# A change to a kernel

A Trainium2 kernel in raw Bass. Each change is traced through the code before it is run; then its result is given, and at the end why.

## The inputs

From the reference program:

~~~python
D_MODEL = 1024
BATCH = 1
SEQ = 256
DEPTH = 2
HEAD_DIM = 64
ROPE_THETA = 10000.0
A_Q_HEADS = 8
A_KV_HEADS = 2
A_WINDOW = 128
A_BLOCK = 128
B_Q_HEADS = 8
B_Q_RANK = 256
B_IDX_HEADS = 8
B_IDX_DIM = HEAD_DIM
B_TOPK_MAX = 256
B_QBLOCK = 128
C_HEADS = 16
C_BLOCK = 256
C_TOPK = 3
C_QCHUNK = 16
D_FF = 4 * D_MODEL
N_EVEN = (DEPTH + 1) // 2
N_ODD = DEPTH // 2
DN_ALPHA = (2 * DEPTH) ** 0.25
DN_BETA = (8 * DEPTH) ** -0.25
LN_EPS = 1e-5
RMS_EPS = 1e-6
AB_WIDTHS = (A_Q_HEADS * HEAD_DIM, A_KV_HEADS * HEAD_DIM, A_KV_HEADS * HEAD_DIM,
             B_Q_RANK, HEAD_DIM, HEAD_DIM, B_IDX_DIM, B_IDX_HEADS)
AB_IN_WIDTH = sum(AB_WIDTHS)
AB_MIX_WIDTH = (A_Q_HEADS + B_Q_HEADS) * HEAD_DIM
C_WIDTH = C_HEADS * HEAD_DIM
GRID_W = 64
NUM_MIXERS = 2
MIX_WIDTH = D_MODEL
A_HEADS = MIX_WIDTH // HEAD_DIM
A_WIN_ROWS = 8
A_WIN_COLS = 16
B_Q_HEADS_2 = MIX_WIDTH // HEAD_DIM
B_KV_HEADS = 4
B_QBLK = 128
ROPE_SECTION = HEAD_DIM // 2
PLE_DIM = 256
NORM_EPS = 1e-6
def setup_inputs(seed=0):
    out = dict(first_inputs(seed))
    for name, value in second_inputs(seed + 1).items():
        if name != "x":
            out[name + "_2"] = value
    return out
def setup_inputs(seed=0):
    import zlib
    import numpy as np
    out = dict(_drawn_inputs(seed))
    spreads = {}
    factors = {'ab_q_norm': 8.0,
     'ab_sinks': 8.0,
     'norm_g_2': 3.835,
     'a_rpb_2': 6.535,
     'b_q_norm_2': 8.0,
     'b_k_norm_2': 8.0,
     'ple_norm_g_2': 4.694}
    for name, (base, spread) in spreads.items():
        noise = np.random.default_rng([zlib.crc32(name.encode()), seed]).standard_normal(out[name].shape)
        drawn = base * np.exp(spread * noise) if base else spread * noise
        out[name] = __import__('jax').numpy.asarray(drawn.astype(out[name].dtype))
    for name, factor in factors.items():
        out[name] = (out[name] * factor).astype(out[name].dtype)
    return out
~~~

## The kernel

This version passes the check below. Parts that the changes do not touch are left out, as marked.

~~~python
from contextlib import ExitStack
import numpy as np
import concourse.bass as bass
from concourse import mybir
F32 = mybir.dt.float32
F32R = mybir.dt.float32r
BF16 = mybir.dt.bfloat16
I32 = mybir.dt.int32
U32 = mybir.dt.uint32
ALU = mybir.AluOpType
ACT = mybir.ActivationFunctionType
AX = mybir.AxisListType.X
P = 128
S = 256
T = S // P
D = 1024
KD = D // P
HD = 64
# ... lines 19 to 22 left out
RMS_EPS = 1e-6
# ... lines 24 to 26 left out
GRID = 64
# ... lines 28 to 39 left out
PAIRS_HELD = 3
# ... lines 41 to 80 left out
def make_plan(R):
    plan, tiles = [], []
    count = {"split": 0, "ada": 0, "sums": 0, "product": 0, "job": 0, "rows": 0, "cut": 0, "pair": 0, "index": 0, "gated": 0, "ssq": 0, "high": 0, "x": 0, "half": 0}
# ... lines 84 to 92 left out
    def rows():
        return tick("rows")
    def add(kind, **k):
        plan.append({"kind": kind, **k})
        return plan[-1]
# ... lines 98 to 109 left out
    def job(kind, pairs=None, **k):
        return add(kind, banks=banks(pairs), job=tick("job"), **k)
    def linear(w, c0, width, kc, lhs, end, between=None):
        return linears([(w, c0, width, kc, lhs, end)], between)[0]
    def opened(w, c0, width, kc, lhs, end, pairs=None):
# ... lines 115 to 128 left out
    def evicted(*items):
        return [(b, used + 1) for it in items for b, used in it["banks"]]
# ... lines 131 to 151 left out
    def split_rows(src, chunks, dst, wait, affine=None, halves=(0, 1), turned=None, after=None, pairs=None):
        for half in halves:
# ... lines 154 to 177 left out
        it = job("gate_row", pairs, s=s, how=how, after=value)
        summed[2] = it["job"]
        return it
    def turn(cols, slots, after, wait=0, shared=0, bank=7, engine="act"):
        return add("turn", cols=cols, slots=slots, after=after, wait=wait, shared=shared, engine=engine, banks=banks((bank,)), job=tick("job"))
# ... lines 183 to 189 left out
    def attention(spec):
# ... lines 191 to 193 left out
        def scores(p, turned, pairs=(2, 3)):
            mode, two = spec[2 * p][0], [i[1:] for i in spec[2 * p:2 * p + 2]]
# ... lines 196 to 198 left out
        def values(p, after=()):
# ... lines 200 to 205 left out
    def ada_tiles(n, bank=None):
# ... lines 207 to 230 left out
        it = add("columns", s=s, part=part, how=how, after=value, banks=bk[:1], job=tick("job"))
# ... lines 232 to 234 left out
    def mlp(layer, end):
# ... lines 236 to 241 left out
        def up(g, ada=()):
            for j in range(2):
                bk = banks()
                for h in range(2):
                    c0 = g * 1024 + j * 512 + h * 256
# ... lines 247 to 282 left out
        it = add("ln", s=s)
# ... lines 284 to 298 left out
    early = [job("turn_early", (4 + 2 * half, 5 + 2 * half), src="x", a=4 * half, n=4, dst="ht", wait=0,
# ... lines 300 to 332 left out
    scores, probs, values = attention([("window", h // 2, h % 2, 4 + h // 4, 640 + HD * (h // 4), h) for h in range(8)]
                                      + [("sparse", 8 + h // 2, h % 2, 6, 1088, 8 + h) for h in range(8)])
# ... lines 335 to 392 left out
    scores, probs, values = attention([("causal", h // 2, h % 2, 8 + h // 2, 2048 + HD * h, h) for h in range(16)])
# ... lines 394 to 397 left out
    def turn_pair(p, items, wait):
        turned[p] = turn([P * p, D + P * p], (p, 8 + p), evicted(*items), wait)
    pair[0] = 0
    q[0](0)
    q0 = q[0](1)
# ... lines 403 to 416 left out
    q1 = q[1](1)
# ... lines 418 to 454 left out
    def out_rows(i, steps, col):
# ... lines 456 to 469 left out
        for n in range(2):
            linear(R["ple_w_proj_2"][i], n * 512, 512, 2, "plt", ("tok", n * 512, 0.5, 512))
# ... lines 472 to 481 left out
    q, k, v = ([opened(w, c0 + j * 512, 512, KD, "ht", ("tok", c0 + j * 512, (0, 0), 512), None if j == 0 and c0 < 2 * D else (0, 1))
                for j in range(2)] for c0 in (0, D, 2 * D))
    g = [opened(w, 3 * D + j * 512, 512, KD, "ht", ("silu", 3 * D + j * 512, (0, 1), 512, j), (0, 1)) for j in range(2)]
    scores, probs, values = attention([("near", h // 2, h % 2, 8 + h // 2, 2048 + HD * h, h) for h in range(16)])
# ... lines 486 to 488 left out
    q0 = q[0](1)
# ... lines 490 to 493 left out
    bias_rows = count["rows"]
    v[0](0)
    turn_pair(0, (q0, k0), bias_rows)
    v0 = v[0](1)
    scores(0, [turned[0]])
    turn_pair(1, (q0, k0), bias_rows)
    q[1](0)
    scores(1, [turned[1]]), probs(0)
    turn_pair(2, (q0, k0), bias_rows)
    q1 = q[1](1)
    scores(2, [turned[2]]), values(0, (v0,)), probs(1)
    turn_pair(3, (q0, k0), bias_rows)
# ... lines 506 to 511 left out
    turn_pair(4, (q1, k1), bias_rows)
    v1 = v[1](1)
    scores(4, [turned[4]])
    turn_pair(5, (q1, k1), bias_rows)
    g[0](0)
    scores(5, [turned[5]]), probs(4)
    turn_pair(6, (q1, k1), bias_rows)
    g[0](1)
    scores(6, [turned[6]]), values(4, (v1,)), probs(5)
    turn_pair(7, (q1, k1), bias_rows)
# ... lines 522 to 529 left out
        y[1](0)
        split(1)
    out_rows(0, after_near, 3 * D)
    w = R["b_w_in_2"][0]
    def second_half():
        x_rows(VEC_B["norm_g"] + KD, 1)
# ... lines 536 to 550 stand in the diff
        turned[p] = turned[p + 1] = turn([P * p, P * (p + 1)], (p, p + 1), evicted(q0 if first else q1), q0_rows if first else q1_rows,
# ... lines 552 to 561 stand in the diff
    g[1](1)
    scores(2, [turned[2]]), values(0, (kv,)), probs(1)
    turn_two(4)
    scores(3, []), values(1), probs(2)
    turn_two(6)
    scores(4, [turned[4]]), values(2), probs(3)
# ... lines 568 to 578 left out
    add("final", ssq=count["ssq"], rows=tick("rows", 2))
    ordered = [i for i in plan if i["kind"] not in ("ada_sum", "ada_product", "ada_rows", "affine", "columns")]
    for it, after in zip(ordered, ordered[1:]):
# ... lines 582 to 584 left out
    assert count["ada"] == 12 * N_SUB
    split = [t for t in tiles if t["kind"] == "split"]
# ... lines 587 to 595 left out
    for t in order:
        slot = min(range(RAW_SLOTS), key=lambda i: (held[i]["turn"] if held[i] else -1, i))
        filled[slot] += 1
        t["slot"], t["full"], t["old"] = slot, 16 * filled[slot], held[slot]
        held[slot] = t
    return plan, order, split, [t for t in tiles if t["kind"] == "sums"], [t for t in tiles if t["kind"] == "product"]
def block_kernel(nc, R, out, toeplitz):
    plan, order, split, sum_tiles, product_tiles = make_plan(R)
    p_after = [2 * (max(i["g"] for i in plan if i["kind"] == "probs" and i["mode"] == mode) + 1) for mode in ("near", "full")]
    with ExitStack() as ctx:
        def sb(name, shape, dt=F32):
            return ctx.enter_context(nc.sbuf_tensor(name, shape, dt))
        def sem(name):
            return ctx.enter_context(nc.semaphore(name))
        x = sb("x", [P, T, D])
        u = sb("u", [P, T, D])
# ... lines 612 to 615 left out
        tok = sb("tok", [P, T, 4 * D])
        qkt = sb("qkt", [P, 16, S])
        near_bias = sb("near_bias", [P, 16, 6 * GRID])
        raw = sb("raw", [P, RAW_SLOTS, TILE])
        w_hi = sb("w_hi", [P, HIGH_SLOTS, TILE], F32R)
        full = sb("full", [P, 4, 512])
        probs = sb("probs", [P, 2, 2, T, S])
# ... lines 623 to 635 left out
        gain = sb("gain", [P, 2, HD])
# ... lines 637 to 640 left out
        small = sb("small", [P, 3, 16])
        bits = sb("bits", [P, 16], U32)
        rstd = sb("rstd", [P, 16])
        sinks = sb("sinks", [P, 2, 8])
        nmx = sb("nmx", [P, PAIRS_HELD, T, 2])
# ... lines 646 to 651 left out
        smask = sb("smask", [P, T, S], BF16)
        def over(owner, offset, name, shape, dt=F32):
            return nc.alloc_sbuf_tensor_at(name, shape, dt, offset=nc.lookup_mloc(owner).addr + offset)
        w_lo = over(raw, 0, "w_lo", [P, RAW_SLOTS, TILE], F32R)
        hid_hi = over(tok, 0, "hid_hi", [P, 2, KD, S], F32R)
        hid_lo = over(tok, 2 * KD * S * 4, "hid_lo", [P, 2, KD, S], F32R)
        g_row = over(near_bias, 0, "g_row", [P, D])
        b_row = over(near_bias, 4 * D, "b_row", [P, D])
        ada_sum = over(near_bias, 12 * D, "ada_sum", [P, 3, D])
        late_sum = over(qkt, 0, "late_sum", [P, 2, D])
        gate_row = over(near_bias, 8 * D, "gate_row", [P, D])
        score = over(plt_hi, 0, "score", [P, T, S])
        near_rev = over(qkt, 0, "near_rev", [P, 48, GRID])
        rpb_rows = over(qkt, 12 * D, "rpb_rows", [16, 7, 128])
        rpb_in_rows = over(probs_t, 0, "rpb_in_rows", [16, 7, 31])
        vec_rows = over(qkt, 4 * D, "vec_rows", [P, 2, P])
        early_consts = over(qkt, 8 * D, "early_consts", [P, N_CONST - N_KEPT])
        ax = over(near_bias, 8 * D, "ax", [P, 2, 2, T, HD])
# ... lines 670 to 675 stand in the diff
        assert nc.lookup_mloc(near_bias).dims[1] >= 24 * D
        bank = [ctx.enter_context(nc.psum_tensor(f"bank{b}", [P, 512], F32)) for b in range(8)]
        raw_in = [sem(f"raw_in{i}") for i in range(RAW_SLOTS)]
        const_in = sem("const_in")
        vec_in = sem("vec_in")
        x_in = sem("x_in")
# ... lines 682 to 691 left out
        low_done = sem("low_done")
        tile_done = sem("tile_done")
        half_done = sem("half_done")
        sums_done = sem("sums_done")
        product_done = sem("product_done")
        job_done = sem("job_done")
# ... lines 698 to 704 stand in the diff
        affine_ready = sem("affine_ready")
        resid_done = sem("resid_done")
        first_rows = sem("first_rows")
        x_ready = sem("x_ready")
        rms_ready = sem("rms_ready")
        ssq_ready = sem("ssq_ready")
# ... lines 711 to 725 left out
        pool_step = sem("pool_step")
# ... lines 727 to 739 left out
        def source(it, t, c):
            if it["src"] == "cq":
                return tok[:, t, 768 + c * P:768 + (c + 1) * P]
            if it["src"][0] == "p":
                return p_rows[:, t, c * P:(c + 1) * P]
            return sources[it["src"]][:, t, c * P:(c + 1) * P]
        def sums_of(it):
            return (late_sum if (it["s"], it["part"]) in LATE else ada_sum)[:, it["part"], :]
        def came(engine, it, t):
            if t == 0:
                engine.wait_ge(half_done, it["half"])
            else:
                engine.wait_ge(tile_done, it["tile"] + 1)
        def rope_products(ops, q, ta, tb, nh, cos, sin, groups, half):
            heads_of = "p (h d) -> p h d"
            ops.tensor_tensor(ta.rearrange(heads_of, h=nh), q, cos.unsqueeze(1).broadcast_to([P, nh, HD]),
                              ALU.mult)
            for a in range(2):
                qv = q.rearrange("p h (g a d) -> p h g a d", g=groups, a=2)[:, :, :, 1 - a, :]
                tv = tb.rearrange("p (h g a d) -> p h g a d", h=nh, g=groups, a=2)[:, :, :, a, :]
                sv = sin.rearrange("p (g a d) -> p g a d", g=groups, a=2)[:, :, a, :].unsqueeze(1).broadcast_to([P, nh, groups, half])
# ... lines 761 to 765 left out
        def parts(it):
            return (plt_hi, plt_lo) if it["dst"] == "plt" else (ht_hi, ht_lo)
        def head_cols(mode, t):
            return P * (t + 1) if mode in ("causal", "window", "sparse", "index") else S
# ... lines 770 to 776 left out
        def _(sp):
# ... lines 778 to 789 left out
            for r, t in enumerate(order):
# ... lines 791 to 800 left out
                dst = raw_tile(t).rearrange("p (k n) -> p k n", k=t["kc"])
                sp.dma_start(dst, t["view"]).then_inc(raw_in[t["slot"]], 16)
# ... lines 803 to 807 left out
        def _(pool):
            norms = [i for i in plan if i["kind"] == "ln"]
            tables = [i["rows"] for i in plan if i["kind"] == "bias_table"]
            def bias_rows():
# ... lines 812 to 818 left out
                for half in range(2):
                    pool.dma_start(toeplitz[half, :, :, :], rpb_rows[:, 1 - half:7 - half, :]).then_inc(pad_out, 16)
                pool.wait_ge(pad_out, 32)
                for i, part in enumerate((1, 0)):
                    if i:
                        pool.wait_ge(rows_ready, tables[0])
                    for half in range(2):
                        pool.dma_start(
                            near_rev[half * GRID:(half + 1) * GRID, :, :],
                            bass.AP(toeplitz, ((half * 2 + part) * 48) * 128 + 1, [[1, GRID], [128, 48], [1, GRID]]),
                        ).then_inc(bias_in[part], 16)
            pool.dma_start(sinks[:, 0, :], R["ab_sinks"][0].partition_broadcast(P)).then_inc(misc_in, 16)
            pool.dma_start(gain[:, 0, :], R["b_q_norm_2"][0].partition_broadcast(P)).then_inc(misc_in, 16)
            pool.dma_start(gain[:, 1, :], R["b_k_norm_2"][0].partition_broadcast(P)).then_inc(misc_in, 16)
            for s in range(N_SUB):
# ... lines 834 to 837 left out
                pool.dma_start(gate_row[:, :], R["ada_b"][s // 2, s % 2, 2 * D:3 * D].partition_broadcast(P)).then_inc(gate_in, 16)
# ... lines 839 to 845 left out
                    nc.gpsimd.tensor_tensor(x[:, t, :], u[:, t, :], g_row[:, :], ALU.mult).then_inc(pool_step, 1)
                    pool_steps[0] += 1
                    pool.wait_ge(pool_step, pool_steps[0])
                    nc.gpsimd.tensor_tensor(x[:, t, :], x[:, t, :], b_row[:, :], ALU.add).then_inc(resid_done, 1)
            for i in range(2):
                pool.wait_ge(probs_turned, p_after[i])
# ... lines 852 to 866 stand in the diff
            steps = [0]
            def link(ins):
                steps[0] += 1
                ins.then_inc(act_step, 1)
                act.wait_ge(act_step, steps[0])
            highs = [0]
# ... lines 873 to 876 left out
            def high_part(n):
                t = split[n]
                act.wait_ge(raw_in[t["slot"]], t["full"])
# ... lines 880 to 882 left out
            def squares(t, n):
                nc.scalar.activation(junk[:, :], x[:, t, n * 512:(n + 1) * 512], ACT.Square,
# ... lines 885 to 889 left out
            nc.scalar.activation(cs[:, 1, :], vec[:, VEC_A["c"]:VEC_A["c"] + KD], ACT.Tanh, scale=0.5).then_inc(tanh_ready, 1)
# ... lines 891 to 893 left out
            for it in plan:
# ... lines 895 to 899 left out
                elif kind == "low_rank":
                    for b, used in it["after"]:
                        act.wait_ge(bank_free[b], used)
                    for t in range(T):
                        nc.scalar.activation(junk[:, 0:256], tok[:, t, 768:1024], ACT.Square, accum_out=ssq[:, t, 0:1]).then_inc(ssq_ready, 1)
                        squared[0] += 1
                        act.wait_ge(ssq_ready, squared[0])
                elif kind == "turn_split":
# ... lines 908 to 915 left out
                    for c in range(m):
                        dst, ps = full[:, b % 4, c * S:(c + 1) * S], bank[b][:, c * S:(c + 1) * S]
                        k = it["a"] + c
                        if it["affine"] is None:
                            ins = nc.scalar.activation(dst, ps, ACT.Copy)
                        elif it["affine"][0] == "affine":
                            ins = nc.scalar.activation(dst, ps, ACT.Identity, scale=aff[:, it["affine"][1], 0, k:k + 1],
                                                       bias=aff[:, it["affine"][1], 1, k:k + 1])
                        else:
                            v = N_VEC_A + it["affine"][1] + k
                            ins = nc.scalar.activation(dst, ps, ACT.Copy, scale=vec[:, v:v + 1])
                    ins.then_inc(bank_free[b], 1)
                    act.wait_ge(bank_free[b], used + 1)
                    nc.scalar.activation(hi, full[:, b % 4, 0:m * S].rearrange("p (c s) -> p c s", c=m), ACT.Copy)\
# ... lines 930 to 942 left out
                elif kind in ("tokens", "hidden"):
# ... lines 944 to 948 left out
                    if end == "hidden":
# ... lines 950 to 953 left out
                        link(nc.scalar.activation(full[:, b, :], bank[b][:, :], ACT.Relu))
                        nc.scalar.activation(full[:, b, :], full[:, b, :], ACT.Square).then_inc(bank_free[b], 1)
                        act.wait_ge(bank_free[b], used + 1)
                        nc.scalar.activation(hid_hi[:, it["buf"], it["c0"]:it["c0"] + 2, :],
                                             full[:, b, :].rearrange("p (c s) -> p c s", c=2), ACT.Copy).then_inc(high_copied, 1)
                    elif end[0] in ("tok", "silu"):
                        c0, scale, width = end[1:4]
                        if isinstance(scale, tuple):
                            act.wait_ge(rms_ready, scale[0] + 1)
                        for t, (b, used) in enumerate(it["banks"]):
                            came(act, it, t)
                            value = rms[:, scale[0], scale[1], t:t + 1] if isinstance(scale, tuple) else scale
                            ins = nc.scalar.activation(tok[:, t, c0:c0 + width], bank[b][:, 0:width], ACT.Copy, scale=value)
# ... lines 967 to 972 stand in the diff
                            squares(t, end[1])
                    elif end[0] == "ple":
                        act.wait_ge(rms_ready, end[2] + 1)
                        for t, (b, used) in enumerate(it["banks"]):
                            came(act, it, t)
                            nc.scalar.activation(full[:, 2 * end[1] + t, :], bank[b][:, :], ACT.Tanh, scale=rms[:, end[2], 1, t:t + 1])\
                                .then_inc(bank_free[b], 1)
                        for t in range(T):
                            act.wait_ge(x_ready, it["x"] - T + t + 1)
                            squares(t, end[1])
                elif kind == "resid" and it["s"] == 3:
                    for t in range(T):
                        act.wait_ge(*((resid_done, T * 3 + 1) if t else (first_rows, 1)))
                        for n in range(2):
                            squares(t, n)
# ... lines 988 to 997 left out
                elif kind == "scores":
                    mode, g = it["mode"], it["g"]
                    for j in range(2):
                        b, _ = it["banks"][j]
                        r = g % PAIRS_HELD
                        if mode == "window":
# ... lines 1004 to 1006 left out
                        if g >= 2:
                            act.wait_ge(probs_turned, 2 * (g - 2) + j + 1)
                        if mode == "window":
                            hh = it["heads"][j][4]
                            nc.scalar.activation(sink_exp[:, r, :, j], nmx[:, r, :, j], ACT.Exp, bias=sinks[:, 0, hh:hh + 1])
# ... lines 1012 to 1018 stand in the diff
                    g = it["g"]
                    for j in range(2):
                        b, _ = it["banks"][j]
                        act.wait_ge(probs_turned, 2 * g + j + 1)
                        if g >= 1:
                            act.wait_ge(head_out, 2 * g + j - 1)
                        dst, n = turned_view(it["mode"], j)
                        nc.scalar.activation(dst, bank[b][:, 0:n], ACT.Copy).then_inc(bank_free[b], 1)
        @block.tensor
        def _(pe):
# ... lines 1029 to 1032 left out
            for it in plan:
# ... lines 1034 to 1041 left out
                elif kind == "ada_product":
# ... lines 1043 to 1049 left out
                    pe.wait_ge(raw_in[t["slot"]], t["full"])
                    w = raw_tile(t).rearrange("p (k n) -> p k n", k=2)
                    for i in range(2):
                        c = cs[:, 0, it["k"] + i:it["k"] + i + 1].broadcast_to([P, 32])
                        for half in range(2):
                            g = 32 * (2 * i + half)
                            mm = nc.tensor.matmul(bank[b][g:g + 32, :], c, w[:, i, half * 512:(half + 1) * 512],
# ... lines 1057 to 1073 left out
                elif kind == "gate_row":
# ... lines 1075 to 1079 left out
                    for n, (b, _) in enumerate(it["banks"]):
                        if it["how"] == "sums":
                            mm = nc.tensor.matmul(bank[b][:, :], const("ones").broadcast_to([P, P]), ada_sum[:, 2, n * 512:(n + 1) * 512],
# ... lines 1083 to 1087 left out
                elif kind == "turn_early" or kind == "turn_split" and not it.get("turned"):
# ... lines 1089 to 1091 left out
                    if it["wait"] and it["src"] != "xhat":
# ... lines 1093 to 1103 left out
                    if it["src"][0] == "p":
                        pe.wait_ge(p_in[it["src"][1]], 16)
# ... lines 1106 to 1113 left out
                elif kind == "turn":
                    enter(it["banks"])
                    enter(it["after"])
                    if it["shared"]:
                        pe.wait_ge(pool_rows, it["shared"])
# ... lines 1119 to 1126 left out
                elif kind == "tokens":
# ... lines 1128 to 1139 left out
                    for t, (b, _) in enumerate(it["banks"]):
                        dst = bank[b][:, 0:it["width"]]
# ... lines 1142 to 1149 left out
                elif kind == "hidden":
# ... lines 1151 to 1156 left out
                    for c in range(2):
                        dst = bank[b][:, c * S:(c + 1) * S]
# ... lines 1159 to 1166 left out
                elif kind in ("scores", "index"):
                    mode = it.get("mode", "index")
# ... lines 1169 to 1172 left out
                    for t in range(T):
# ... lines 1174 to 1178 left out
                        for j in range(2):
                            qc, half, kc = it["heads"][j][0:3]
# ... lines 1181 to 1188 left out
                    for mm in done:
                        mm.then_inc(index_scores if mode == "index" else scores_ready, 1)
                elif kind == "probs":
                    mode, g = it["mode"], it["g"]
# ... lines 1193 to 1203 left out
                elif kind == "values":
                    mode = it["mode"]
# ... lines 1206 to 1222 left out
        def _(dve):
            steps = [0]
            def link(ins):
                steps[0] += 1
                ins.then_inc(dve_step, 1)
                dve.wait_ge(dve_step, steps[0])
            def affine(at):
                shift, scale = mod[:, at, 0:KD], mod[:, at, KD:2 * KD]
# ... lines 1231 to 1253 left out
            def rsqrt(v, n):
                y, a, b = rstd[:, 0:n], small[:, 1, 0:n], small[:, 2, 0:n]
                link(nc.vector.tensor_scalar(bits[:, 0:n], v.bitcast(U32), 1, None, ALU.logical_shift_right))
                link(nc.vector.tensor_scalar(y.bitcast(U32), bits[:, 0:n], -1.0, RSQRT_MAGIC, ALU.mult, ALU.add))
                for _ in range(3):
                    link(nc.vector.tensor_tensor(a, y, y, ALU.mult))
                    link(nc.vector.scalar_tensor_tensor(b, a, -0.5, v, ALU.mult, ALU.mult))
                    link(nc.vector.scalar_tensor_tensor(y, b, 1.5, y, ALU.add, ALU.mult))
            def rope(it, cos, sin, groups, half, tiles=range(T)):
                for n, (col, nh, dup, step) in enumerate(it["what"]):
                    for t in tiles:
                        w = nh * HD
                        q = tok[:, t, col:col + nh * step].rearrange("p (h d) -> p h d", h=nh)[:, :, 0:HD]
                        ta, tb = tmp_a[:, 0:w], tmp_b[:, 0:w]
                        ins = rope_products(nc.vector, q, ta, tb, nh, cos(t), sin(t), groups, half)
                        link(ins)
                        if dup is None:
                            ins = nc.vector.tensor_tensor(tok[:, t, col:col + w], ta, tb, ALU.add)
                        else:
                            for r in range(2):
                                o = tok[:, t, dup:dup + 2 * w].rearrange("p (h r d) -> p h r d", h=nh, r=2)[:, :, r, :]
                                ins = nc.vector.tensor_tensor(o, ta.rearrange("p (h d) -> p h d", h=nh),
                                                              tb.rearrange("p (h d) -> p h d", h=nh), ALU.add)
                        if n == len(it["what"]) - 1 and t == tiles[-1]:
                            ins.then_inc(rows_ready, 1)
                            dve.wait_ge(rows_ready, it["rows"])
                        else:
                            link(ins)
            def projected(it):
                for b, used in it["after"]:
                    dve.wait_ge(bank_free[b], used)
# ... lines 1285 to 1315 left out
            for it in plan:
                kind = it["kind"]
                if kind == "ada_sum":
# ... lines 1319 to 1322 left out
                    dve.wait_ge(raw_in[ta["slot"]], ta["full"])
                    w = raw_tile(ta).rearrange("p (k n) -> p k n", k=2)
                    dst = sums_of(it)
# ... lines 1326 to 1333 left out
                elif kind == "columns":
# ... lines 1335 to 1337 left out
                    bias = vec[:, 3 * KD * it["s"] + at:3 * KD * it["s"] + at + KD]
                    dst, src = mod[:, it["s"], at:at + KD], bank[b][:, 0:KD]
                    if it["how"] == "rows":
                        dst, bias = (v.rearrange("p (c i) -> p i c", c=2) for v in (dst, bias))
                        src = src.rearrange("p (i c) -> p i c", c=2)
                    nc.vector.tensor_tensor(dst, src, bias, ALU.add).then_inc(bank_free[b], 1)
# ... lines 1344 to 1372 left out
                elif kind == "turn_split":
                    dve.wait_ge(job_done, it["job"])
                    hi_all, lo_all = parts(it)
                    if len(it["banks"]) > 1:
                        b, used = it["banks"][1]
                        c0 = it["a"] + 2
                        hi, lo = hi_all[:, c0:c0 + 2, :], lo_all[:, c0:c0 + 2, :]
                        for c in range(2):
                            k = it["a"] + 2 + c
                            dst, ps = full[:, b % 4, c * S:(c + 1) * S], bank[b][:, c * S:(c + 1) * S]
# ... lines 1383 to 1397 left out
                    c0 = it["a"]
# ... lines 1399 to 1405 left out
                elif kind in ("tokens", "hidden"):
# ... lines 1407 to 1411 left out
                    if end == "hidden":
# ... lines 1413 to 1416 left out
                        nc.vector.tensor_tensor(full[:, b, :], full[:, b, :], full[:, b, :], ALU.mult).then_inc(bank_free[b], 1)
# ... lines 1418 to 1436 left out
                    elif end[0] == "silu":
                        for t, (b, used) in enumerate(it["banks"]):
                            dve.wait_ge(bank_free[b], used + 1)
                            g = tok[:, t, end[1]:end[1] + 512]
                            link(nc.vector.scalar_tensor_tensor(g, full[:, 2 * end[4] + t, :], 1.0, g, ALU.add, ALU.mult))
# ... lines 1442 to 1447 left out
                    elif end[0] == "ple":
                        cols = slice(end[1] * 512, (end[1] + 1) * 512)
                        for t, (b, used) in enumerate(it["banks"]):
                            dve.wait_ge(bank_free[b], used + 1)
                            link(nc.vector.scalar_tensor_tensor(tmp_a[:, :], full[:, 2 * end[1] + t, :], 1.0, tok[:, t, cols], ALU.add, ALU.mult))
                            nc.vector.tensor_tensor(x[:, t, cols], x[:, t, cols], tmp_a[:, :], ALU.add).then_inc(x_ready, 1)
                            dve.wait_ge(x_ready, it["x"] - T + t + 1)
                elif kind == "ln":
                    for t in range(T):
                        link(nc.vector.bn_aggr(meanvar[:, t, :], stats[:, t, :, :]))
                    link(nc.vector.tensor_scalar(small[:, 0, 0:T], meanvar[:, :, 1], LN_EPS, None, ALU.add))
                    rsqrt(small[:, 0, 0:T], T)
                    for t in range(T):
                        nc.vector.tensor_scalar(u[:, t, :], u[:, t, :], meanvar[:, t, 0:1], rstd[:, t:t + 1],
# ... lines 1462 to 1468 left out
                elif kind in ("rms", "final"):
                    dve.wait_ge(ssq_ready, it["ssq"])
                    v = small[:, 0, 0:T]
                    link(nc.vector.tensor_tensor(v, ssq[:, :, 0], ssq[:, :, 1], ALU.add))
                    link(nc.vector.tensor_scalar(v, v, 1.0 / D, RMS_EPS, ALU.mult, ALU.add))
                    rsqrt(v, T)
                    if kind == "rms":
                        link(nc.vector.tensor_copy(rms[:, it["i"], 0, :], rstd[:, 0:T]))
                        nc.vector.tensor_scalar(rms[:, it["i"], 1, :], rstd[:, 0:T], 0.5, None, ALU.mult).then_inc(rms_ready, 1)
# ... lines 1478 to 1480 left out
                    for t in range(T):
                        nc.vector.scalar_tensor_tensor(u[:, t, :], x[:, t, :], rstd[:, t:t + 1], g_final[:, :], ALU.mult, ALU.mult)\
                            .then_inc(rows_ready, 1)
                        dve.wait_ge(rows_ready, it["rows"] - T + t + 1)
                elif kind == "low_rank":
                    dve.wait_ge(ssq_ready, it["ssq"])
                    v = small[:, 0, 0:T]
                    link(nc.vector.tensor_scalar(v, ssq[:, :, 0], 1.0 / 256, RMS_EPS, ALU.mult, ALU.add))
                    rsqrt(v, T)
                    for t in range(T):
                        ins = nc.vector.tensor_scalar(tok[:, t, 768:1024], tok[:, t, 768:1024], rstd[:, t:t + 1], None, ALU.mult)
                        if t == T - 1:
                            ins.then_inc(rows_ready, 1)
                            dve.wait_ge(rows_ready, it["rows"])
# ... lines 1495 to 1503 stand in the diff
                        q = tok[:, t, col:col + w]
                        link(nc.vector.tensor_tensor(tmp_a[:, 0:w], q, q, ALU.mult))
                        link(nc.vector.tensor_reduce(small[:, 0, t * nh:(t + 1) * nh], tmp_a[:, 0:w].rearrange("p (h d) -> p h d", h=nh), AX, ALU.add))
                    v = small[:, 0, 0:T * nh]
                    link(nc.vector.tensor_scalar(v, v, 1.0 / HD, RMS_EPS, ALU.mult, ALU.add))
# ... lines 1509 to 1522 stand in the diff
                        for t in range(T):
                            cs_t = const("axcos")[:, t * HD:(t + 1) * HD]
                            sn_t = const("axsin")[:, t * HD:(t + 1) * HD].rearrange("p (g a d) -> p g a d", g=2, a=2)
                            gv = gain[:, g, :].rearrange("p (g a d) -> p g a d", g=2, a=2)
# ... lines 1527 to 1533 stand in the diff
                        dve.wait_ge(resid_done, T * 3 + 1)
                    dve.wait_ge(bias_in[part], 32)
                    dst = near_bias[:, 8 * part:8 * part + 8, :].rearrange("p h (r k) -> p (h r) k", k=GRID)
                    nc.vector.tensor_tensor(dst, const("near").unsqueeze(1).broadcast_to([P, 48, GRID]), near_rev[:, :, ::-1], ALU.subtract)\
                        .then_inc(rows_ready, 1)
                    dve.wait_ge(rows_ready, it["rows"])
                elif kind == "index":
                    if it["p"] == 0:
                        link(nc.vector.tensor_scalar(iw[:, :, :], tok[:, :, 1216:1224], IW_SCALE, None, ALU.mult))
                    for j in range(2):
                        b, used = it["banks"][j]
                        i = it["heads"][j][3]
                        dve.wait_ge(bank_free[b], used + 1)
                        for t in range(T):
                            m = head_cols("index", t)
                            src, w = biased[:, j, t, 0:m], iw[:, t, i:i + 1]
                            if i == 0:
                                ins = nc.vector.tensor_scalar(score[:, t, 0:m], src, w, None, ALU.mult)
                            else:
                                ins = nc.vector.scalar_tensor_tensor(score[:, t, 0:m], src, w, score[:, t, 0:m], ALU.mult, ALU.add)
# ... lines 1554 to 1559 left out
                elif kind == "topk":
# ... lines 1561 to 1565 left out
                    if it["first"] == 12:
                        for t in range(T):
                            m = P * (t + 1)
                            link(nc.vector.tensor_scalar(smask[:, t, 0:m], score[:, t, 0:m], PICKED / 2, -MASKED, ALU.is_gt, ALU.mult))
                            own = smask[:, t, t * P:m]
# ... lines 1571 to 1574 left out
                elif kind == "scores":
                    mode, g = it["mode"], it["g"]
                    r = g % PAIRS_HELD
                    for j in range(2):
                        b, used = it["banks"][j]
                        hh = it["heads"][j][4]
                        dve.wait_ge(scores_ready, 2 * g + j + 1)
                        least = nmx[:, r, :, j]
                        if mode == "near":
                            if it["p"]:
                                dve.wait_ge(probs_ready, 2 * it["p"] + j - 1)
                            for t in range(T):
                                o = (2 - 2 * t) * GRID
                                ins = nc.vector.scalar_tensor_tensor(biased[:, j, t, :], bank[b][:, t * S:(t + 1) * S], -SCALE,
                                                                     near_bias[:, hh, o:o + S], ALU.mult, ALU.add)
                            ins.then_inc(bank_free[b], 1)
# ... lines 1591 to 1597 stand in the diff
                        if mode != "window":
                            ins.then_inc(negmax_ready, 1)
                    if mode == "window":
                        link(ins)
                        hh = it["heads"][0][4]
                        least = nmx[:, r, :, :]
                        nc.vector.tensor_tensor(least, least, sinks[:, 1, hh:hh + 2].unsqueeze(1).broadcast_to([P, T, 2]), ALU.min)\
                            .then_inc(band_ready, 1)
                elif kind == "values":
                    mode, g = it["mode"], it["g"]
                    r = g % PAIRS_HELD
                    b, used = it["banks"][0]
                    hh = it["heads"][0][4]
                    if it["p"] == 0 and mode in ("causal", "near"):
                        dve.wait_ge(resid_done, {"causal": 2 * T, "near": 3 * T + 1}[mode])
                    if mode == "window":
# ... lines 1614 to 1616 left out
                    o = u[:, :, hh * HD:(hh + 2) * HD].rearrange("p t (h d) -> p t h d", h=2)
                    nc.vector.tensor_tensor(o, bank[b][:, 0:T * P].rearrange("p (t h d) -> p t h d", t=T, h=2),
                                            rs[:, :, :].unsqueeze(3).broadcast_to([P, T, 2, HD]), ALU.mult).then_inc(bank_free[b], 1)
                    dve.wait_ge(bank_free[b], used + 1)
                elif kind == "gated":
                    for t in range(T):
                        o = u[:, t, it["half"] * 512:(it["half"] + 1) * 512]
                        nc.vector.tensor_tensor(o, o, tok[:, t, it["col"]:it["col"] + 512], ALU.mult).then_inc(gate_done, 1)
# ... lines 1625 to 1627 left out
def kernel(**inputs):
# ... lines 1629 to 1631 left out
    arrays, rows = {}, {}
    for name in _INS:
        a = np.ascontiguousarray(inputs[name])
        arrays[f"in_{name}"] = a
        rows[name] = nc.dram_tensor(f"in_{name}", a.shape, mybir.dt.from_np(a.dtype), kind="ExternalInput").ap()
    arrays["in_consts"] = constants()
    rows["consts"] = nc.dram_tensor("in_consts", (P, N_CONST), F32, kind="ExternalInput").ap()
    out = nc.dram_tensor("out_0", (1, S, D), F32, kind="ExternalOutput").ap()
# ... lines 1640 to 1643 left out
~~~

## The check

Each version is built for the chip and then run in the instruction-level simulator with its race detector on. The run must end, and the outputs must be finite and agree with the reference within bounds. A version can fail by a data race, a semaphore race, a deadlock, NaN or inf, wrong values, a read of memory that it has not written, or a refusal by the build. The simulator fills memory that was never written with NaN and refuses most reads of bytes that still belong to an earlier tile.

## Change 1, to the kernel above

~~~diff
--- before.py
+++ after.py
@@ -536,15 +536,18 @@
         norm_rms(2)
     pair[0] = 0
     kv, q0 = linears([(w, c0, 512, KD, "ht", ("tok", c0, (2, 0), 512)) for c0 in (1024, 0)], second_half)
-    add("qk_rope", what=[(1024, 4, 2560, HD)], gain="k", shared=0, rows=rows(), after=evicted(kv))
+    q0["squares"] = 0
+    add("k_rope", what=[(1024, 4, 2560, HD)], rows=rows(), after=evicted(kv))
     key_rows = count["rows"]
-    add("qk_rope", what=[(0, 8, None, HD)], gain="q", shared=1, rows=rows(), after=evicted(q0))
-    q0_rows = count["rows"]
     q1 = opened(w, 512, 512, KD, "ht", ("tok", 512, (2, 0), 512), (0, 1))
     g = [opened(w, (3 + j) * 512, 512, KD, "ht", ("silu", (3 + j) * 512, (2, 1), 512, j), (0, 1)) for j in range(2)]
     scores, probs, values = attention([("full", h // 2, h % 2, 8 + h // 4, 1280 + HD * (h // 4), h) for h in range(16)])
-    q1(0)
+    q1(0, 1)
+    add("q_rope", what=[(0, 8, None, HD)], half=0, rows=rows(), after=evicted(q0))
+    q0_rows = count["rows"]
     q1 = q1(1)
+    q1["squares"] = 1
+    add("q_scale", half=0)
     key_turned = [turn([2560 + P * (j + i) for i in range(2)], (8 + j, 9 + j), evicted(kv), key_rows, bank=6 + j // 2) for j in (0, 2)]
     def turn_two(p):
         first = p < 4
@@ -552,10 +555,11 @@
                                          shared=1 if first else 2)
     g[0](0)
     turn_two(0)
-    add("qk_rope", what=[(512, 8, None, HD)], gain="q", shared=2, rows=rows(), after=evicted(q1))
+    add("q_rope", what=[(512, 8, None, HD)], half=1, rows=rows(), after=evicted(q1))
     q1_rows = count["rows"]
     g[0](1)
     scores(0, key_turned + [turned[0]])
+    add("q_scale", half=1)
     turn_two(2)
     g[1](0)
     scores(1, []), probs(0)
@@ -670,6 +674,9 @@
         angle = over(biased, 0, "angle", [P, 3, T, HD])
         junk = over(probs, 4 * D, "junk", [P, 512])
         g_final = over(near_bias, 0, "g_final", [P, D])
+        q_square = over(near_bias, 12 * D, "q_square", [P, T, 512])
+        q_sum = over(smask, 0, "q_sum", [P, T, 8])
+        q_norm = over(smask, 2 * T * 8 * 4, "q_norm", [P, T, 16])
         p_rows = over(probs, 0, "p_rows", [P, T, S])
         pool_a = over(biased, 0, "pool_a", [P, 512])
         pool_b = over(biased, 2 * D, "pool_b", [P, 512])
@@ -698,7 +705,9 @@
         bank_free = [sem(f"bank_free{b}") for b in range(8)]
         high_copied = sem("high_copied")
         split_done = sem("split_done")
-        scaled = sem("scaled")
+        axes_ready = sem("axes_ready")
+        q_ready = sem("q_ready")
+        squares_ready = sem("squares_ready")
         pool_rows = sem("pool_rows")
         rows_ready = sem("rows_ready")
         silu_ready = sem("silu_ready")
@@ -852,15 +861,19 @@
                 pool.dma_start(p_rows[:, :, :], R["p_2"][i, 0].rearrange("(t p) d -> p t d", p=P)).then_inc(p_in[i], 16)
                 if i == 0:
                     for it in plan:
-                        if it["kind"] == "qk_rope" and it["shared"]:
-                            pool.wait_ge(scaled, it["shared"])
+                        if it["kind"] == "q_rope":
+                            for b, used in it["after"]:
+                                pool.wait_ge(bank_free[b], used)
+                            if it["half"] == 0:
+                                pool.wait_ge(axes_ready, 1)
+                            pool.wait_ge(squares_ready, T * (it["half"] + 1))
                             q = tok[:, 1, it["what"][0][0]:it["what"][0][0] + 512]
                             rope_products(nc.gpsimd, q.rearrange("p (h d) -> p h d", h=8), pool_a[:, :], pool_b[:, :], 8, ax[:, 0, 0, 1, :], ax[:, 0, 1, 1, :], 2, HD // 4)\
                                 .then_inc(pool_step, 1)
                             pool_steps[0] += 1
                             pool.wait_ge(pool_step, pool_steps[0])
                             nc.gpsimd.tensor_tensor(q, pool_a[:, :], pool_b[:, :], ALU.add).then_inc(pool_rows, 1)
-                            pool.wait_ge(pool_rows, it["shared"])
+                            pool.wait_ge(pool_rows, it["half"] + 1)
                     pool.dma_start(g_final[:, :], R["final_norm_g_2"].partition_broadcast(P)).then_inc(final_in, 16)
         @block.scalar
         def _(act):
@@ -967,6 +980,11 @@
                             if end[0] == "silu":
                                 ins = nc.scalar.activation(full[:, 2 * end[4] + t, :], bank[b][:, :], ACT.Tanh, scale=value)
                             ins.then_inc(bank_free[b], 1)
+                            if "squares" in it:
+                                act.wait_ge(bank_free[b], used + 1)
+                                if it["squares"]:
+                                    act.wait_ge(q_ready, 1)
+                                nc.scalar.activation(q_square[:, t, :], tok[:, t, c0:c0 + width], ACT.Square).then_inc(squares_ready, 1)
                     elif end[0] == "y_rms":
                         for t, (b, used) in enumerate(it["banks"]):
                             act.wait_ge(bank_free[b], used + 1)
@@ -1012,7 +1030,8 @@
                         for t in range(T):
                             m = head_cols(mode, t)
                             src = biased[:, j, t, :] if mode == "near" else bank[b][:, t * S:t * S + m]
-                            ins = nc.scalar.activation(probs[:, g % 2, j, t, 0:m], src, ACT.Exp, bias=nmx[:, r, t, j:j + 1], scale=-1.0,
+                            by = q_norm[:, t, it["heads"][j][4]:it["heads"][j][4] + 1] if mode == "full" else -1.0
+                            ins = nc.scalar.activation(probs[:, g % 2, j, t, 0:m], src, ACT.Exp, bias=nmx[:, r, t, j:j + 1], scale=by,
                                                        accum_out=sums[:, r, t, j:j + 1])
                         ins.then_inc(probs_ready if mode == "near" else bank_free[b], 1)
                 elif kind == "probs":
@@ -1495,9 +1514,8 @@
                 elif kind == "rope":
                     projected(it)
                     rope(it, lambda t: cosr[:, t, :], lambda t: sinr[:, t, :], 1, HD // 2)
-                elif kind == "qk_rope":
+                elif kind == "k_rope":
                     projected(it)
-                    g = 0 if it["gain"] == "q" else 1
                     col, nh = it["what"][0][0:2]
                     w = nh * HD
                     for t in range(T):
@@ -1509,14 +1527,21 @@
                     rsqrt(v, T * nh)
                     for t in range(T):
                         q = tok[:, t, col:col + w].rearrange("p (h d) -> p h d", h=nh)
-                        ins = nc.vector.tensor_tensor(q, q, rstd[:, t * nh:(t + 1) * nh].unsqueeze(2).broadcast_to([P, nh, HD]), ALU.mult)
-                        if t == 0 or not it["shared"]:
-                            link(ins)
-                    if it["shared"]:
-                        ins.then_inc(scaled, 1)
-                        dve.wait_ge(scaled, it["shared"])
-                    rope(it, lambda t: ax[:, g, 0, t, :], lambda t: ax[:, g, 1, t, :], 2, HD // 4,
-                         range(1) if it["shared"] else range(T))
+                        link(nc.vector.tensor_tensor(q, q, rstd[:, t * nh:(t + 1) * nh].unsqueeze(2).broadcast_to([P, nh, HD]), ALU.mult))
+                    rope(it, lambda t: ax[:, 1, 0, t, :], lambda t: ax[:, 1, 1, t, :], 2, HD // 4)
+                elif kind == "q_rope":
+                    for t in range(T):
+                        dve.wait_ge(squares_ready, T * it["half"] + t + 1)
+                        link(nc.vector.tensor_reduce(q_sum[:, t, :], q_square[:, t, :].rearrange("p (h d) -> p h d", h=8), AX, ALU.add))
+                    nc.vector.tensor_scalar(small[:, 0, :], q_sum[:, :, :].rearrange("p t h -> p (t h)"), 1.0 / HD, RMS_EPS, ALU.mult, ALU.add)\
+                        .then_inc(q_ready, 1)
+                    dve.wait_ge(q_ready, it["half"] + 1)
+                    projected(it)
+                    rope(it, lambda t: ax[:, 0, 0, t, :], lambda t: ax[:, 0, 1, t, :], 2, HD // 4, range(1))
+                elif kind == "q_scale":
+                    rsqrt(small[:, 0, :], T * 8)
+                    dst = q_norm[:, :, 8 * it["half"]:8 * it["half"] + 8]
+                    link(nc.vector.tensor_scalar(dst, rstd[:, :].rearrange("p (t h) -> p t h", t=T), -1.0, None, ALU.mult))
                 elif kind == "axial_tables":
                     link(nc.vector.tensor_scalar(gain[:, 0, :], gain[:, 0, :], -SCALE, None, ALU.mult))
                     for g in range(2):
@@ -1527,7 +1552,11 @@
                             dst = ax[:, g, 1, t, :].rearrange("p (g a d) -> p g a d", g=2, a=2)
                             link(nc.vector.tensor_tensor(ax[:, g, 0, t, :], cs_t, gain[:, g, :], ALU.mult))
                             for a in range(2):
-                                link(nc.vector.tensor_tensor(dst[:, :, a, :], sn_t[:, :, a, :], gv[:, :, 1 - a, :], ALU.mult))
+                                ins = nc.vector.tensor_tensor(dst[:, :, a, :], sn_t[:, :, a, :], gv[:, :, 1 - a, :], ALU.mult)
+                                if g == 0 or t == 0 or a == 0:
+                                    link(ins)
+                    ins.then_inc(axes_ready, 1)
+                    dve.wait_ge(axes_ready, 1)
                 elif kind == "bias_table":
                     part = it["part"]
                     if part == 0:
@@ -1591,7 +1620,8 @@
                             dve.wait_ge(bank_free[b], used + 1)
                             ins = nc.vector.tensor_reduce(least, biased[:, j, :, :], AX, ALU.min)
                         elif mode == "full":
-                            ins = nc.vector.tensor_reduce(least, bank[b][:, :].rearrange("p (t k) -> p t k", t=T), AX, ALU.min)
+                            link(nc.vector.tensor_reduce(least, bank[b][:, :].rearrange("p (t k) -> p t k", t=T), AX, ALU.min))
+                            ins = nc.vector.scalar_tensor_tensor(least, least, -1.0, q_norm[:, :, hh], ALU.mult, ALU.mult)
                         else:
                             for t in range(T):
                                 ins = nc.vector.tensor_reduce(nmx[:, r, t, j:j + 1], bank[b][:, t * S:t * S + head_cols(mode, t)], AX, ALU.min)
~~~

### Trace

1. Hunks in order.
- Plan: one `qk_rope` becomes `k_rope`, the others `q_rope` (half 0, 1), plus two `q_scale` items. `q0["squares"]=0`, `q1["squares"]=1`, and `q1(0)` becomes `q1(0, 1)`.
- Overlays: `q_square` over `near_bias`; `q_sum` and `q_norm` over `smask`.
- Semaphores: `scaled` goes; `axes_ready`, `q_ready`, `squares_ready` come.
- Pool: waits `bank_free`, `axes_ready`, `squares_ready`.
- ScalarE: Square into `q_square`; Exp takes `q_norm` as scale in mode `full`.
- VectorE: `k_rope`, `q_rope`, `q_scale`, the end of `axial_tables`, the `full` minimum.

2. Algebra. Before, q was multiplied by rstd ahead of the rotation. The rotation is linear within a head, so the per-row, per-head factor can move behind the product. The `gain[:, 0, :]` row carries `-SCALE`, so the bank holds -s for raw q. `q_norm` is -rstd. Exp computes (-s)(-rstd) + bias = s·rstd + bias. The bias is `least * -1.0 * q_norm` = min(-s)·rstd = -max(s·rstd), since rstd is positive. The values agree. Keys keep their own normalisation and use `ax[:, 1]`.

3. Shapes. `q_norm[:, :, hh]` is [P, 2] like `nmx[:, r, :, j]`. The heads tuple after `i[1:]` is (h//2, h%2, 8+h//4, col, h), so index 4 is h, 0 to 15. `small[:, 0, :]` is 16 wide = T*8, and `rstd[:, :]` is 16, split t=2, h=8. Half 1 writes columns 8:16. The statistic per head is sum/64 + eps, as in the removed code. ScalarE takes per-partition scale and bias pointers, and both lie in SBUF.

4. Bytes. `q_square` takes 12288 to 16384 of a 24576-byte `near_bias`. `ax` is 8192 to 10240, `g_final` 0 to 4096: disjoint. `smask` is 2*256*2 = 1024 bytes; `q_sum` takes 0 to 64, `q_norm` 128 to 256. No growth.

5. Does ScalarE write `q_square` while VectorE still reads `near_bias` (heads 8 to 10)? Those reads are the near `scalar_tensor_tensor` operations. After each the VectorE queue waits `bank_free[b], used + 1`, then reduces and increments `negmax_ready`. ScalarE takes the near pairs in plan order before the tokens of q0, and their Exp needs that minimum. The exact wait stands in left-out lines, but the Exp reads `nmx` there in the passing kernel. `ada_sum` shares these bytes; the bias table was written over them already behind `resid_done`, so its readers were finished. Closed.

6. Who else reads `smask`? It is built at `topk` for the sparse mode. Its users belong to the first attention. Causal and near phases follow, with every `scores_ready` taken by VectorE, so the write of `q_sum` is behind them. No later use is printed.

7. `squares_ready` by hand. Tokens of q0: t=0 copy to `tok`, inc bank, wait `used + 1`, Square, value 1; t=1 gives 2. VectorE half 0 waits 1, reduces t=0, waits 2, reduces t=1. Pool waits 2. Tokens of q1: t=0 waits `q_ready` 1, Square, 3; t=1 gives 4. VectorE half 1 waits 3 and 4, Pool waits 4. Only ScalarE increments, and the Trainium skill's PSUM page gives the ScalarE queue as strict FIFO. The reuse of `q_square[:, 0, :]` is guarded: `q_ready` reaches 1 on the `tensor_scalar` after both linked reductions.

8. Can the rotation overwrite `tok` before the Square has read it? VectorE rotates only t=0, after waiting for 2 (or 4). Pool rotates t=1 after the same count. Both also wait for the banks of the item. ScalarE reads t=1 of half 0 before value 2. Closed.

9. Is there a cycle through `q_ready`? ScalarE at the q1 tokens needs VectorE's half 0, which stands earlier in the plan than `q1(1)`. That needs squares from the q0 tokens, earlier still. Had `q_rope` stayed after `q1(1)`, ScalarE would still only wait on VectorE, whose tokens branch may wait on ScalarE; the chosen order avoids this. Half 1: q1 tokens, then `q_rope`, in order. Pool depends on near probs, tables and squares only. PE's `turn_two(0)` waits `q0_rows` and `pool_rows` 1, both reachable.

10. `rows()` numbering: key, q half 0, q half 1, in plan order and VectorE order; `rope` with `range(1)` increments at t=0 since `tiles[-1]` is 0. Pool's `pool_rows` goes 1, 2, matching `shared=1` and `shared=2`.

11. `small[:, 0, :]` lives between `q_rope` and `q_scale`. Half 0: only the q1 tokens lie between. Half 1: `g[0](1)` and `scores(0)`, neither of which writes `small` or `rstd` in the printed branches. The rotation uses `tmp_a` and `tmp_b`. So rsqrt sees the right sums.

12. `q_norm` first reads. `q_scale` half 0 precedes `scores(0)`; half 1 stands after scores(0) but before scores(4), which is the first with heads 8, 9. In `scores(0)` the reads are columns 0 and 1, so the half 1 write does not touch them. ScalarE's read follows VectorE's linked write through the minimum it waits for.

13. `axial_tables`: the last instruction (g=1, t=1, a=1) is the only one unlinked; it increments `axes_ready` and VectorE waits 1. All others are linked, so Pool's wait for 1 covers the tables. Pool's `pool_a` lies over `biased`; by `squares_ready` 2 ScalarE has passed its near Exps, and VectorE's reads of `biased` preceded them.

14. The `full` minimum: the reduction is now linked, so the in-place scaling reads finished values and PSUM reading has ended before ScalarE's Exp begins. The `nmx` slot is first written at the same place as before.

15. `q1(0, 1)`: the function that `opened` returns is left out, so the second argument cannot be judged. The other printed calls pass one argument. This is the remaining uncertainty, with any consumer of the old kind name in left-out lines.

16. Weighing: no printed line yields a race, stall or wrong value. The riskiest new access is the second Square into `q_square[:, 0, :]`, closed by `act.wait_ge(q_ready, 1)`. The forecast is a pass.

Verdict before the run: it passes the check (chance of passing: 80 in 100).

### Result

The version passed the check. It also gave the right result on a Trainium2 chip.

## Why change 1 passed

A near version failed with a data race:

~~~text
RaceCondition: Single-core race (core 0)
WRITE(tok) without proper synchronization with prior op READ(tok) which is Activation instruction #511, but this WRITE is only synchronized with Activation instructions through #510.
Prior Instruction I-1777 : ACT Activation wait:S[bank_free3]>=47 out=[dt.float32@q_square_67_set+512:[[1024, 128], [1, 512]]] in=[dt.float32@tok_set+4096:[[8192, 128], [1, 512]], 0, 1, 0] func=ActivationFunctionType.Square  update:S[squares_ready]++1
[cut]
~~~

From that version to this one:

~~~diff
--- before.py
+++ after.py
@@ -867,4 +867,5 @@
                             if it["half"] == 0:
                                 pool.wait_ge(axes_ready, 1)
+                            pool.wait_ge(squares_ready, T * (it["half"] + 1))
                             q = tok[:, 1, it["what"][0][0]:it["what"][0][0] + 512]
                             rope_products(nc.gpsimd, q.rearrange("p (h d) -> p h d", h=8), pool_a[:, :], pool_b[:, :], 8, ax[:, 0, 0, 1, :], ax[:, 0, 1, 1, :], 2, HD // 4)\
~~~

The easiest place to break is the handover of `tok[:, 1, ...]` from ScalarE to Pool. ScalarE copies a bank into `tok`, increments `bank_free[b]`, waits for that value, and then reads the same columns again with Square, which increments `squares_ready`. Pool rotates those columns in place. Its `bank_free` waits order it only behind the copy. `pool.wait_ge(squares_ready, T * (it["half"] + 1))` waits for 2, then 4, so both Squares of the half have finished reading.

The near version lacks exactly that line. Its message names the READ: Activation instruction #511, a Square reading `tok` at +4096 with row 8192. That is t = 1, columns 0 to 511, half 0. Its output at `q_square` +512 is also t = 1. The synchronization reaches only #510, likely the copy whose increment Pool's bank wait saw. The message does not print the writer; likely it is Pool's `tensor_tensor(q, pool_a[:, :], pool_b[:, :], ALU.add)`.

The deciding rule comes from the code and message: a wait met by the copy does not cover a later read on the same engine. The Trainium skill's overview adds that engines run in parallel and synchronize only through semaphores. The near version on a chip: not run.

The trace in hindsight. The forecast was right. Step 8 decided it: Pool rotates t=1 "after the same count", so after the Squares. Step 16 ranked another access, the second write of `q_square[:, 0, :]`, as riskiest; the near run exposed the one in step 8.

Step 9 has two false phrases. "Had `q_rope` stayed after `q1(1)`": the removed q item stood before `q1(0)`. "Pool depends on near probs, tables and squares only": it also waits on `bank_free[b]` for each bank in `it["after"]`.

Step 5 rested on a left-out wait, step 6 on unprinted users of `smask`, and step 15 left the second argument of `q1(0, 1)` open. The pass settles that it builds and that these reuses raise no fault in the simulator.

To carry over. When a change adds a second read of a buffer behind the copy that signalled it, check that every engine overwriting the buffer in place is ordered behind that read, here by a wait for the read's own semaphore, and not only behind the copy.
